# Two-layer trunk with gated FFNs and a latent-attention and pooling mixer

A Trainium2 kernel in raw Bass, and a series of changes to it. Each change is traced through the code, then its result is given.

Each of the two layers runs a gated FFN, a mixer of latent attention and window pooling, and a second FFN. The sync engine streams 99 weight groups a layer through a three-slot ring `raw`. Scalar copies each group into `w_hi`, the remainder is subtracted into `w_lo`, and the tensor engine multiplies in three passes, with fp32 activations split into high and low parts in the same way. Hand-written semaphores order everything: `raw_landed[r]` counts DMA completions, `w_hi_done` and `w_lo_done` count converted groups, and `w_used` frees a slot's converted weights. A load waits on `w_lo_done`, so a slot of `raw` is refilled only after its previous group has been subtracted.

## The inputs

The reference program's inputs, by name, type and shape:

~~~text
x: float32 [1, 256, 1024]
positions: int32 [1, 256]
norm_ffn1: float32 [2, 1024]
ffn1_up: float32 [2, 1024, 5632]
ffn1_down: float32 [2, 2816, 1024]
norm_mix: float32 [2, 1024]
w_in: float32 [2, 1024, 3264]
b_gate: float32 [2, 2048]
pool_maps: float32 [2, 4, 128, 128]
pool_scale: float32 [2, 512]
w_pool_proj: float32 [2, 512, 1024]
q_latent_norm: float32 [2, 384]
w_uq: float32 [2, 384, 1536]
kv_latent_norm: float32 [2, 256]
w_ukv: float32 [2, 256, 2048]
w_attn_proj: float32 [2, 1024, 1024]
w_out: float32 [2, 1024, 1024]
norm_ffn2: float32 [2, 1024]
ffn2_up: float32 [2, 1024, 5632]
ffn2_down: float32 [2, 2816, 1024]
final_norm: float32 [1024]
~~~

## The kernel

This version passes the check below. Parts that the changes do not touch are left out, as marked.

~~~python
import numpy as np
from contextlib import ExitStack
import concourse.bass as bass
from concourse import mybir
F32 = mybir.dt.float32
F32R = mybir.dt.float32r
I32 = mybir.dt.int32
ACT = mybir.ActivationFunctionType
ALU = mybir.AluOpType
AX = mybir.AxisListType
P = 128
S, D, DEPTH = 256, 1024, 2
TB = S // P
KD = D // P
HEADS, NOPE, ROPE, VD = 8, 128, 64, 128
QK = NOPE + ROPE
QR, KVR = 384, 256
WINDOWS = (2, 4, 8, 16)
PG = len(WINDOWS)
RAMP = max(WINDOWS)
POOL = PG * P
FF = 2816
EPS = 1e-6
THETA = 10000.0
SCALE = float(QK) ** -0.5
MASKED = -1e30
CH = 256
NCH = FF // CH
KCH = CH // P
GROUP = 2048
RING = 3
N512 = 512
PAIRS = HEADS // 2
C_POOL, C_Q, C_KV, C_GATE = 0, POOL, POOL + QR, POOL + QR + KVR + ROPE
KVW = KVR + ROPE
FFN_GROUPS = 3 * NCH
M_Q, M_KV, M_POOL, M_G0, M_G1, M_G2, M_MAPS, M_G3 = 0, 2, 4, 6, 8, 10, 12, 13
M_PAIR = 15
M_PP = M_PAIR + 2 * PAIRS
M_AP = M_PP + 2
M_WO = M_AP + 4
MIX_GROUPS = M_WO + 4
MIX0 = FFN_GROUPS
FFN2_0 = FFN_GROUPS + MIX_GROUPS
GROUPS = 2 * FFN_GROUPS + MIX_GROUPS
UPS = (NCH, 1, NCH - 1)
assert GROUPS % RING == 0 and FFN2_0 % RING == 0 and FFN_GROUPS % RING == 0
ROUND = 1.5 * 2.0 ** 23
TWO_PI = (6.28125, float(np.float32(0.0019350051879882812)), 3.0199159819344e-07)
PI_LOW = float(np.nextafter(np.float32(np.pi), np.float32(0)))
ROT_STEPS = 5 + TB + 2 * 8 + 6
QN, QRO, KN, VV = range(4)
PART_ORDER = [(p, part) for p in range(2) for part in (QN, QRO, KN, VV)]
PART_ORDER += [(2, QN), (2, QRO), (2, KN), (3, QN), (3, QRO), (2, VV), (3, KN), (3, VV)]
GU_BANK, TR_BANK = 4, 6
NORM_T_BANK = ((6, 7), (0, 2))
MERGE_T_BANK = ((6, 7), (3, 1))
def shape_constants():
# ... lines 59 to 73 left out
    freq_f = np.tile(freq, 4)[:, None] * np.ones((1, S), np.float32)
    phase_f = np.repeat([quarter, quarter, 0, 0], half)[:, None] * np.ones((1, S), np.float32)
    sign_f = np.repeat([1, 1, -1, 1], half)[:, None] * np.ones((1, S), np.float32)
    freq_t = np.tile(freq, 4 * TB)[None] * np.ones((P, 1), np.float32)
    phase_t = np.tile(np.repeat([quarter, quarter, 0, 0], half), TB)[None] * np.ones((P, 1), np.float32)
    sign_t = np.tile(np.repeat([1, 1, -1, 1], half), TB)[None] * np.ones((P, 1), np.float32)
# ... lines 80 to 86 left out
    def __init__(self, sem, per_layer, first=0):
        self.sem, self.per_layer, self.first = sem, per_layer, first
    def upto(self, layer, n):
        return layer * self.per_layer + (n + self.first)
def trunk(nc, x_in, positions, gains, ffn1_up, ffn1_down, w_in, b_gate, pool_maps, pool_scale,
          w_pool_proj, q_latent_norm, w_uq, kv_latent_norm, w_ukv, w_attn_proj, w_out,
          ffn2_up, ffn2_down, c_ident, c_causal, c_window, c_inv_count, c_rotary, out):
    with ExitStack() as ctx:
        def sb(name, shape, dt=F32):
            return ctx.enter_context(nc.sbuf_tensor(name, shape, dt))
        def sem(name):
            return ctx.enter_context(nc.semaphore(name))
        def event(name, per_layer, first=0):
            return Event(sem(name), per_layer, first)
# ... lines 101 to 124 left out
        psum = ctx.enter_context(nc.psum_tensor("psum", [P, 8, N512], F32))
# ... lines 126 to 138 left out
        def pair(p, part):
            buf = (xT, pair1)[p % 2]
            return buf[:, :, 2 * part:2 * part + 2, :]
        NSQ, NMS, NRS = 0, 2, 4
        LSQ, LMS, LRS = 6, 10, 14
        SMX, SNM, SSUM, SINV = 18, 22, 26, 28
        stat2 = sb("stat2", [P, 2, 16])
        half_neg, neg_one = sb("half_neg", [P, 2]), sb("neg_one", [P, 4])
        table_junk = sb("table_junk", [P, 1])
        pos_col_i, pos_col = sb("pos_col_i", [P, TB], I32), sb("pos_col", [P, TB])
        rotary = gates[:, 0, 0:6 * S].rearrange("p (c n) -> p c n", c=3)
        freq, phase, sign = (rotary[:, i, :] for i in range(3))
        pos_row_i = gates[:, 0, 6 * S:7 * S].bitcast(I32)
        pos_row = gates[:, 0, 7 * S:8 * S]
        product = gates[:, 0, 6 * S:8 * S]
        turns = gates[:, 1, 0:2 * S]
        causal_f = turns[:, 0:P]
        window_f = gates[:, 1, 2 * S:8 * S]
        square_junk = scores[:, :, :].rearrange("p a n -> p (a n)")[:, 0:D]
        ROWS = (slice(0, S), slice(S, 2 * S), slice(2 * S, 2 * S + P), slice(2 * S + P, 3 * S))
        loads_begun = sem("loads_begun")
        raw_landed = [sem(f"raw_landed{i}") for i in range(RING)]
        x_landed = [sem(f"x_landed{t}") for t in range(TB)]
        ident_landed, gain0_landed = sem("ident_landed"), sem("gain0_landed")
        const_landed, out_landed = sem("const_landed"), sem("out_landed")
        gain_landed, latg_landed, bias_landed = sem("gain_landed"), sem("latg_landed"), sem("bias_landed")
        w_hi_done = event("w_hi_done", GROUPS)
        w_lo_done = event("w_lo_done", GROUPS, RING)
        w_used = event("w_used", GROUPS, RING)
        exponent_set, pos_landed = sem("exponent_set"), sem("pos_landed")
        out_rows = sem("out_rows")
        rot_step, rotary_ready = sem("rot_step"), event("rotary_ready", 1)
        QUARTERS = 2 * TB
# ... lines 172 to 208 left out
        ups, downs = (ffn1_up, ffn2_up), (ffn1_down, ffn2_down)
        def blk(t):
            return slice(t * P, (t + 1) * P)
        def flat(v, i):
            return v[:, i].rearrange("p a n -> p (a n)")
        def products(eng, L, ev, i, t, g):
            if t == 0:
                eng.wait_ge(ev.sem, ev.upto(L, i + 1))
            else:
                eng.wait_ge(w_used.sem, w_used.upto(L, g + 1))
        def quarter(s, h, t):
            return QUARTERS * (s - 1) + TB * h + t + 1
        def half(h):
            return slice(h * N512, (h + 1) * N512)
        def part_count(p, part):
            return PART_ORDER.index((p, part)) + 1
# ... lines 225 to 236 left out
        def tr_view(bank):
            return psum[:, bank, :].rearrange("p (k n) -> p k n", k=4)
        def hid_cols(j):
            return slice(KCH * S, 2 * KCH * S) if isinstance(j, int) and j == NCH - 1 else slice(0, KCH * S)
        def gu_group(f, j):
            return f * FFN2_0 + (1 if isinstance(j, int) and j == 0 else 3 * j)
        def part_products(eng, L, p, part):
            products(eng, L, part_done, 2 * p + part // 2, part % 2, MIX0 + M_PAIR + 2 * p + part // 2)
        def banks(b):
            return psum[:, b:b + 2, :].rearrange("p b n -> p (b n)")
        def mix_source(m, L):
            def rows(w, a, k, c0, n):
                return w[L, a * P:(a + k) * P, c0:c0 + n].rearrange("(k p) n -> p k n", p=P)
# ... lines 250 to 279 left out
            def dst(a, b):
                return lambda s: s[:, 0:3 * N512].rearrange("p (k h n) -> p k h n", k=3, n=P)[:, :, 2:4, a:b]
            def src(a, b):
                return lambda s: s[:, 0:6 * QK].rearrange("p (k h n) -> p k h n", k=3, h=2)[:, :, :, a:b]
            h = ROPE // 2
            return [(lambda s: s[:, 0:3 * N512].rearrange("p (k h n) -> p k h n", k=3, n=P)[:, :, 0:2, :], src(0, NOPE)),
                    (dst(0, 2 * h), src(NOPE, QK)),
                    (dst(2 * h, 3 * h), src(NOPE + h, QK)),
                    (dst(3 * h, 4 * h), src(NOPE, NOPE + h))]
        block = ctx.enter_context(nc.Block())
        @block.sync
        def _(sp):
            def load(L, q, r, src, dst=None):
                if dst is None:
                    k, n = src.shape[1:]
                    dst = raw[:, r, 0:k * n].rearrange("p (k n) -> p k n", k=k)
                sp.wait_ge(w_lo_done.sem, w_lo_done.upto(L, RING * q + r + 1 - RING))
                sp.sem_inc(loads_begun, 1)
                sp.dma_start(dst, src).then_inc(raw_landed[r], 16)
            def load_up(L, f, q, r, j, a):
                src = ups[f][L, a * 4 * P:(a + 1) * 4 * P, :].rearrange("(k p) (u n) -> p k u n", p=P, u=2)
                dst = raw[:, r, :].rearrange("p (k u n) -> p k u n", k=4, u=2)
                load(L, q, r, src[:, :, 0, bass.ds(j * CH, CH)], dst[:, :, 0, :])
                sp.dma_start(dst[:, :, 1, :], src[:, :, 1, bass.ds(j * CH, CH)]).then_inc(raw_landed[r], 16)
            def load_down(L, f, q, r, j):
                load(L, q, r, downs[f][L, bass.ds(j * CH, CH), :].rearrange("(k p) n -> p k n", p=P))
            def ffn(L, f):
                q0 = f * FFN2_0 // RING
                load_up(L, f, q0, 0, 0, 0)
                load_up(L, f, q0, 1, 0, 1)
                with nc.sync.Fori(1, NCH) as j:
                    load_up(L, f, q0 + j - 1, 2, j, 0)
                    load_up(L, f, q0 + j, 0, j, 1)
                    load_down(L, f, q0 + j, 1, j - 1)
                load_down(L, f, q0 + NCH - 1, 2, NCH - 1)
            with nc.sync.Fori(0, DEPTH) as L:
                ffn(L, 0)
                for m in range(MIX_GROUPS):
                    load(L, (MIX0 + m) // RING, m % RING, mix_source(m, L))
                ffn(L, 1)
            out_v = out.rearrange("b (t p) d -> p (b t) d", p=P)
            for t in range(TB):
                sp.wait_ge(out_rows, t + 1)
                sp.dma_start(out_v[:, t], xs[:, t, :]).then_inc(out_landed, 16)
            sp.wait_ge(out_landed, 16 * TB)
        @block.gpsimd
        def _(pool):
            def broadcast(dst, src, landed):
                return pool.dma_start(dst, src.to_broadcast(list(dst.shape))).then_inc(landed, 16)
            pool.memset(half_neg[:, :], -0.5).then_inc(exponent_set, 1)
            pool.memset(neg_one[:, :], -1.0).then_inc(exponent_set, 1)
            pool.wait_ge(raw_landed[1], 32)
            pool.dma_start(rotary, c_rotary).then_inc(pos_landed, 16)
            pool.dma_start(pos_row_i, positions[0:1, :].to_broadcast([P, S])).then_inc(pos_landed, 16)
            with nc.allow_non_contiguous_dma(reason="256 positions"):
                pool.dma_start(pos_col_i[:, :], positions.rearrange("b (t p) -> p (b t)", p=P)).then_inc(pos_landed, 16)
            pool.dma_start(causal_f, c_causal).then_inc(const_landed, 16)
            pool.dma_start(window_f, c_window).then_inc(const_landed, 16)
            broadcast(inv_count[:, :], c_inv_count, const_landed)
            with nc.allow_non_contiguous_dma(reason="1024 scales"):
                pool.dma_start(pscale[:, :, :], pool_scale.rearrange("l (g p) -> p l g", p=P)).then_inc(const_landed, 16)
            def rsqrt(dst, src, width, done):
                return pool.tensor_tensor(dst, src, half_neg[:, 0:width], ALU.pow).then_inc(done.sem, 1)
            def norm_rsqrt(L, s):
                for t in range(TB):
                    pool.wait_ge(ms_done.sem, ms_done.upto(L, TB * s + t + 1))
                    rsqrt(stat[:, NRS + t:NRS + t + 1], stat[:, NMS + t:NMS + t + 1], 1, rstd_done)
            step = [0]
            def rot_op(ins):
                step[0] += 1
                ins.then_inc(rot_step, 1)
                pool.wait_ge(rot_step, step[0])
            def scalar(dst, a, c0, op0, c1=None, op1=None):
                if op1 is None:
                    rot_op(pool.tensor_scalar(dst, a, c0, None, op0))
                else:
                    rot_op(pool.tensor_scalar(dst, a, c0, c1, op0, op1))
            def tensor(dst, a, b, op):
                rot_op(pool.tensor_tensor(dst, a, b, op))
            def rotary_angles():
                pool.wait_ge(pos_landed, 16 * 3)
                rot_op(pool.tensor_copy(pos_row, pos_row_i))
                rot_op(pool.tensor_copy(pos_col[:, :], pos_col_i[:, :]))
                tensor(angle[:, 0:S], pos_row, freq[:, 0:S], ALU.mult)
                for t in range(TB):
                    cols = slice(S + t * P, S + (t + 1) * P)
                    tensor(angle[:, cols], freq[:, cols], pos_col[:, t:t + 1].to_broadcast([P, P]), ALU.mult)
                pool.wait_ge(const_landed, 16 * 4)
                pool.wait_ge(ident_landed, 16)
                rot_op(pool.tensor_copy(ident_r[:, :], ident[:, :]))
                rot_op(pool.tensor_copy(causal_r[:, :], causal_f))
                for unit in (1024.0, 1.0):
                    scalar(turns, angle[:, :], 1.0 / (2 * np.pi * unit), ALU.mult, ROUND, ALU.add)
                    scalar(turns, turns, -ROUND, ALU.add)
                    for c in TWO_PI:
                        scalar(product, turns, -c * unit, ALU.mult)
                        tensor(angle[:, :], product, angle[:, :], ALU.add)
                tensor(angle[:, :], angle[:, :], phase, ALU.add)
                scalar(turns, angle[:, :], PI_LOW, ALU.is_gt, -2 * np.pi, ALU.mult)
                tensor(angle[:, :], angle[:, :], turns, ALU.add)
                scalar(angle[:, :], angle[:, :], PI_LOW, ALU.min, -PI_LOW, ALU.max)
                tensor(angle[:, :], angle[:, :], sign, ALU.mult)
                rot_op(pool.tensor_copy(window[:, :], window_f))
            def normalise(L, p):
                row, st = scores[:, p % 2, :], stat2[:, p % 2, :]
                pool.wait_ge(exp_done.sem, exp_done.upto(L, p + 1))
                pool.tensor_tensor(st[:, 12:16], st[:, 8:12], neg_one[:, :], ALU.pow).then_inc(inv_done.sem, 1)
                pool.wait_ge(inv_done.sem, inv_done.upto(L, p + 1))
                for cols, i, n in ((slice(0, 2 * S), 12, S), (slice(2 * S, 3 * S), 14, P)):
                    v = row[:, cols].rearrange("p (h n) -> p h n", h=2)
                    last = pool.tensor_tensor(v, v, st[:, i:i + 2].unsqueeze(2).to_broadcast([P, 2, n]), ALU.mult)
                last.then_inc(prob_done.sem, 1)
            def next_gain(L, s):
                pool.wait_ge(normed.sem, normed.upto(L, quarter(s, 1, TB - 1)))
                broadcast(gain[:, :], gains[bass.ds(L * 3 + s + 1, 1), :], gain_landed)
            pool.wait_ge(exponent_set, 2)
            def opening(L):
                pool.wait_ge(w_hi_done.sem, w_hi_done.upto(L, 1))
                pool.tensor_tensor(w_lo[:, 0, :], raw[:, 0, :], w_hi[:, 0, :].bitcast(F32),
                                   ALU.subtract).then_inc(w_lo_done.sem, 1)
                norm_rsqrt(L, 0)
            def rest(L):
                broadcast(lat_gain[:, 0:QR], q_latent_norm[bass.ds(L, 1), :], latg_landed)
                broadcast(lat_gain[:, QR:QR + KVR], kv_latent_norm[bass.ds(L, 1), :], latg_landed)
                for t in range(TB):
                    broadcast(gates[:, t, :], b_gate[bass.ds(L, 1), :], bias_landed)
                next_gain(L, 0)
                next_gain(L, 1)
                norm_rsqrt(L, 1)
                for i in range(2):
                    pool.wait_ge(lat_ms.sem, lat_ms.upto(L, i + 1))
                    rs = stat[:, LRS + 2 * i:LRS + 2 * i + 2]
                    rsqrt(rs, stat[:, LMS + 2 * i:LMS + 2 * i + 2], 2, lat_rstd)
                    pool.wait_ge(lat_rstd.sem, lat_rstd.upto(L, i + 1))
                    pool.tensor_tensor(rs, rs, stat[:, NRS:NRS + TB], ALU.mult).then_inc(lat_scale.sem, 1)
                for p in range(PAIRS):
                    normalise(L, p)
                next_gain(L, 2)
                norm_rsqrt(L, 2)
            opening(0)
            rotary_angles()
            assert step[0] == ROT_STEPS, step[0]
            with nc.gpsimd.Fori(1, DEPTH) as L:
                rest(L - 1)
                opening(L)
            rest(DEPTH - 1)
            norm_rsqrt(DEPTH, 0)
        @block.scalar
        def _(act):
            def split(L, q, r, m=None, twos=0):
                per_layer = GROUPS // RING + 2 * UPS[r]
                act.wait_ge(raw_landed[r], (L * per_layer + q + 1 + twos) * 16)
                act.wait_ge(w_used.sem, w_used.upto(L, RING * q + r + 1 - RING))
                for dst, src in split_pieces(m):
                    last = act.activation(dst(w_hi[:, r, :]), src(raw[:, r, :]), ACT.Copy)
                last.then_inc(w_hi_done.sem, 1)
            def split_mix(L, m):
                if m < MIX_GROUPS:
                    split(L, (MIX0 + m) // RING, m % RING, m, UPS[m % RING])
                else:
                    r = m - MIX_GROUPS
                    split(L, FFN2_0 // RING, r, None, UPS[r] + 1)
            def high(L, after, n, dst, src, done):
                act.wait_ge(after.sem, after.upto(L, n))
                act.activation(dst, src, ACT.Copy).then_inc(done.sem, 1)
            def squares(L, s):
                for t in range(TB):
                    act.wait_ge(x_ready.sem, x_ready.upto(L, quarter(s, 1, t)))
                    if t:
                        act.wait_ge(sq_done.sem, sq_done.upto(L, TB * s + t))
                    act.activation(square_junk, x[:, t, :], ACT.Square,
                                   accum_out=stat[:, NSQ + t:NSQ + t + 1]).then_inc(sq_done.sem, 1)
            def norm(L, s, h):
                for t in range(TB):
                    high(L, norm_tr, quarter(s, h, t), xT[:, 0, 4 * h:4 * h + 4, blk(t)],
                         tr_view(NORM_T_BANK[h][t]), norm_hi)
            def rstd(t):
                return stat[:, NRS + t:NRS + t + 1]
            def silu(L, f, j):
                if isinstance(j, int) and j == 0:
                    act.wait_ge(rstd_done.sem, rstd_done.upto(L, 2 * TB * f + TB))
                for t in range(TB):
                    products(act, L, gu_done, f * NCH + j, t, gu_group(f, j))
                    act.activation(silu_sb[:, t, :], psum[:, GU_BANK + t, 0:CH], ACT.Silu,
                                   scale=rstd(t)).then_inc(silu_done.sem, 1)
            def hidden(L, f, j):
                high(L, hid_tr, f * NCH + j + 1, small_T[:, 0, hid_cols(j)], psum[:, TR_BANK, :], hid_hi)
            def ffn(L, f):
                q0 = f * FFN2_0 // RING
                u0, u2 = f * UPS[0], f * UPS[2]
                silu(L, f, 0)
                split(L, q0 + 1, 0, None, u0 + 2)
                with nc.scalar.Fori(1, NCH - 1) as j:
                    split(L, q0 + j, 1, None, (f + 1) * UPS[1])
                    hidden(L, f, j - 1)
                    split(L, q0 + j, 2, None, u2 + j + 1)
                    silu(L, f, j)
                    split(L, q0 + j + 1, 0, None, u0 + j + 2)
                j = NCH - 1
                split(L, q0 + j, 1, None, (f + 1) * UPS[1])
                hidden(L, f, j - 1)
                split(L, q0 + j, 2, None, u2 + UPS[2])
                silu(L, f, j)
                if f == 0:
                    split_mix(L, 0)
                hidden(L, f, j)
# ... lines 486 to 505 left out
            def probs(L, p):
                high(L, prob_tr, p + 1, small_T[:, 0, 0:3 * S], banks(0)[:, 0:3 * S], prob_hi)
            def heads_out(L, p):
                high(L, pv_done, p + 1, flat(oT[:, :, 2 * p:2 * p + 2, :], 0), psum[:, 0, :], o_hi)
            def gate(L, c):
                for t in range(TB):
                    g = gates[:, t, c * N512:(c + 1) * N512]
                    act.wait_ge(gate_biased.sem, gate_biased.upto(L, TB * c + t + 1))
                    act.activation(g, g, ACT.Sigmoid).then_inc(gate_sig.sem, 1)
# ... lines 515 to 522 left out
            def latent(L, i):
                for t in range(TB):
                    high(L, lat_tr, 2 * i + t + 1, latT[:, 0, 3 * i:3 * i + 3, blk(t)],
                         psum[:, (4, 2)[i] + t, 0:3 * P].rearrange("p (k n) -> p k n", k=3), lat_hi)
            def mixer(L):
# ... lines 528 to 537 left out
                split_mix(L, 8)
                act.wait_ge(rot_step, ROT_STEPS)
                act.activation(rot[:, :], angle[:, :], ACT.Sin).then_inc(rotary_ready.sem, 1)
                split_mix(L, 9)
# ... lines 542 to 592 left out
                merge_norm(L, 0)
                split_mix(L, 31)
                merge_norm(L, 1)
                split_mix(L, 32)
                split_mix(L, 33)
                split_mix(L, 34)
                norm(L, 2, 0)
            def merge_norm(L, h):
                for t in range(TB):
                    high(L, mrg_tr, TB * h + t + 1, xT[:, 0, 4 * h:4 * h + 4, blk(t)],
                         tr_view(MERGE_T_BANK[h][t]), mrg_hi)
            act.dma_start(ident[:, :], c_ident).then_inc(ident_landed, 16)
            act.dma_start(x[:, 0, :], x_in[0, blk(0), :]).then_inc(x_landed[0], 16)
            act.dma_start(gain[:, :], gains[0:1, :].to_broadcast([P, D])).then_inc(gain0_landed, 16)
            act.dma_start(x[:, 1, :], x_in[0, blk(1), :]).then_inc(x_landed[1], 16)
            act.wait_ge(exponent_set, 1)
            act.activation(table_junk[:, :], half_neg[:, 0:1], ACT.Silu)
            with nc.scalar.Fori(0, DEPTH) as L:
                split(L, 0, 0, None, 1)
                norm(L, 0, 0)
                split(L, 0, 1, None, 1)
                squares(L, 0)
                split(L, 0, 2, None, 1)
                norm(L, 0, 1)
                ffn(L, 0)
                split_mix(L, 1)
                norm(L, 1, 0)
                split_mix(L, 2)
                norm(L, 1, 1)
                squares(L, 1)
                mixer(L)
                split(L, FFN2_0 // RING, 2, None, UPS[2] + 1)
                norm(L, 2, 1)
                squares(L, 2)
                ffn(L, 1)
            squares(DEPTH, 0)
        @block.vector
        def _(dve):
            def mul_add(dst, a, c, b):
                return dve.scalar_tensor_tensor(out=dst, in0=a, scalar=c, in1=b, op0=ALU.mult, op1=ALU.add)
            def times(dst, a, b):
                return dve.tensor_tensor(dst, a, b, ALU.mult)
            def minus(dst, a, b):
                return dve.tensor_tensor(dst, a, b, ALU.subtract)
            def split(L, q, r, m=None):
                dve.wait_ge(w_hi_done.sem, w_hi_done.upto(L, RING * q + r + 1))
                for dst, src in split_pieces(m):
                    last = minus(dst(w_lo[:, r, :]), src(raw[:, r, :]), dst(w_hi[:, r, :].bitcast(F32)))
                last.then_inc(w_lo_done.sem, 1)
            def split_mix(L, m):
                if m < MIX_GROUPS:
                    split(L, (MIX0 + m) // RING, m % RING, m)
                else:
                    split(L, FFN2_0 // RING, m - MIX_GROUPS)
            def low(L, high_done, n, dst, src, hi, done):
                dve.wait_ge(high_done.sem, high_done.upto(L, n))
                minus(dst, src, hi.bitcast(F32)).then_inc(done.sem, 1)
            def update(L, s, h, t):
                y_ready(dve, L, s, h, t)
                bank = 2 * t + h
                mul_add(x[:, t, half(h)], psum[:, bank, :], 1.0 if s == 2 else 0.5,
                        x[:, t, half(h)]).then_inc(x_ready.sem, 1)
                dve.wait_ge(x_ready.sem, x_ready.upto(L, quarter(s, h, t)))
                gained(L, s, h, t)
            def gained(L, s, h, t):
                times(xs[:, t, half(h)], x[:, t, half(h)], gain[:, half(h)]).then_inc(normed.sem, 1)
            def mean_squares(L, s):
                for t in range(TB):
                    dve.wait_ge(sq_done.sem, sq_done.upto(L, TB * s + t + 1))
                    dve.tensor_scalar(stat[:, NMS + t:NMS + t + 1], stat[:, NSQ + t:NSQ + t + 1], 1.0 / D, EPS,
                                      ALU.mult, ALU.add).then_inc(ms_done.sem, 1)
            def norm_low(L, s, h, t):
                low(L, norm_hi, quarter(s, h, t), xT[:, 1, 4 * h:4 * h + 4, blk(t)],
                    tr_view(NORM_T_BANK[h][t]), xT[:, 0, 4 * h:4 * h + 4, blk(t)], norm_lo)
            def rstd(t):
                return stat[:, NRS + t:NRS + t + 1]
            def boundary(L, s, prepare):
                dve.wait_ge(gain_landed, (L * 3 + s) * 16)
                update(L, s, 0, 0)
                update(L, s, 0, 1)
                prepare[0]()
                norm_low(L, s, 0, 0)
                update(L, s, 1, 0)
                norm_low(L, s, 0, 1)
                update(L, s, 1, 1)
                prepare[1]()
                norm_low(L, s, 1, 0)
                norm_low(L, s, 1, 1)
                mean_squares(L, s)
            def hidden_product(L, f, j):
                for t in range(TB):
                    n = (f * NCH + j) * TB + t + 1
                    dve.wait_ge(silu_done.sem, silu_done.upto(L, n))
                    dve.scalar_tensor_tensor(out=act_sb[:, t, :], in0=psum[:, GU_BANK + t, CH:2 * CH], scalar=rstd(t),
                                             in1=silu_sb[:, t, :], op0=ALU.mult, op1=ALU.mult).then_inc(act_done.sem, 1)
            def hidden(L, f, j):
                low(L, hid_hi, f * NCH + j + 1, small_T[:, 1, hid_cols(j)], psum[:, TR_BANK, :],
                    small_T[:, 0, hid_cols(j)], hid_lo)
            def ffn(L, f):
                q0 = f * FFN2_0 // RING
                hidden_product(L, f, 0)
                split(L, q0 + 1, 0)
                with nc.vector.Fori(1, NCH - 1) as j:
                    split(L, q0 + j, 1)
                    hidden(L, f, j - 1)
                    split(L, q0 + j, 2)
                    hidden_product(L, f, j)
                    split(L, q0 + j + 1, 0)
                j = NCH - 1
                split(L, q0 + j, 1)
                hidden(L, f, j - 1)
                split(L, q0 + j, 2)
                hidden_product(L, f, j)
                if f == 0:
                    split_mix(L, 0)
                hidden(L, f, j)
            def gate(L, c):
                for t in range(TB):
                    g = gates[:, t, c * N512:(c + 1) * N512]
                    dve.wait_ge(bias_landed, (L + 1) * 16 * TB)
                    products(dve, L, gate_done, c, t, MIX0 + (M_G0, M_G1, M_G2, M_G3)[c] + 1)
                    mul_add(g, psum[:, t, :], rstd(t), g).then_inc(gate_biased.sem, 1)
# ... lines 715 to 724 left out
            def latent_mean_squares(L, i):
                n = (QR, KVR)[i]
                dve.wait_ge(lat_sq.sem, lat_sq.upto(L, 2 * i + 2))
                dve.tensor_scalar(stat[:, LMS + 2 * i:LMS + 2 * i + 2], stat[:, LSQ + 2 * i:LSQ + 2 * i + 2],
                                  1.0 / n, EPS, ALU.mult, ALU.add).then_inc(lat_ms.sem, 1)
# ... lines 730 to 744 left out
            def latent(L, i):
                for t in range(TB):
                    low(L, lat_hi, 2 * i + t + 1, latT[:, 1, 3 * i:3 * i + 3, blk(t)],
                        psum[:, (4, 2)[i] + t, 0:3 * P].rearrange("p (k n) -> p k n", k=3),
                        latT[:, 0, 3 * i:3 * i + 3, blk(t)], lat_lo)
            def pool_scale_rows(L, i):
                products(dve, L, pool_done, 0, i, MIX0 + M_MAPS)
                src = banks(6)
                if i == 0:
                    sums, means = (v.rearrange("p (g n) -> p g n", g=PG) for v in (src, tmp))
                    times(means[:, :, 0:RAMP], sums[:, :, 0:RAMP], inv_count[:, :, :])
                    last = times(means[:, :, RAMP:], sums[:, :, RAMP:],
                                 inv_count[:, :, RAMP - 1:RAMP].to_broadcast([P, PG, S - RAMP]))
                else:
                    scale = pscale[:, bass.ds(L, 1), :].rearrange("p l g -> p (l g)")
                    last = dve.tensor_tensor(tmp.rearrange("p (g n) -> p g n", g=PG),
                                             src.rearrange("p (g n) -> p g n", g=PG),
                                             scale.unsqueeze(2).to_broadcast([P, PG, S]), ALU.mult)
                last.then_inc(pool_scaled.sem, 1)
            def pool_low(L, i):
                dst = (poolT, mixT)[i]
                low(L, pool_hi, i + 1, flat(dst, 1), tmp, flat(dst, 0), pool_lo)
            def operands(L, p, which, ahead=None):
                for part in which:
                    src = psum[:, 2 + part, :]
                    if part == QRO:
                        part_products(dve, L, p, part)
                        both = src.rearrange("p (h n) -> p h n", h=2)
                        times(both, both, rot_f.unsqueeze(1).to_broadcast([P, 2, S])).then_inc(rope_done.sem, 1)
                    low(L, part_hi, part_count(p, part), flat(pair(p, part), 1), src, flat(pair(p, part), 0), part_lo)
            def maxima(L, p):
# ... lines 776 to 782 left out
            def probs(L, p):
                low(L, prob_hi, p + 1, small_T[:, 1, 0:3 * S], banks(0)[:, 0:3 * S], small_T[:, 0, 0:3 * S], prob_lo)
            def heads_out(L, p):
                o = oT[:, :, 2 * p:2 * p + 2, :]
                low(L, o_hi, p + 1, flat(o, 1), psum[:, 0, :], flat(o, 0), o_lo)
            def gate_a(L, n):
                for t in range(TB):
                    g = gates[:, t, n * N512:(n + 1) * N512]
                    products(dve, L, a_done, n, t, MIX0 + M_PP + n)
                    times(g, g, psum[:, 2 + 2 * n + t, :]).then_inc(a_gated.sem, 1)
# ... lines 793 to 800 left out
            def merge_low(L, h):
                for t in range(TB):
                    low(L, mrg_hi, TB * h + t + 1, xT[:, 1, 4 * h:4 * h + 4, blk(t)],
                        tr_view(MERGE_T_BANK[h][t]), xT[:, 0, 4 * h:4 * h + 4, blk(t)], mrg_lo)
            def mixer(L):
                split_mix(L, 3)
# ... lines 807 to 815 left out
                for t in range(TB):
                    dve.wait_ge(xp_hi.sem, xp_hi.upto(L, t + 1))
                    dve.scalar_tensor_tensor(out=xpt[:, 1, t, :], in0=psum[:, 6 + t, :], scalar=rstd(t),
                                             in1=xpt[:, 0, t, :].bitcast(F32), op0=ALU.mult,
                                             op1=ALU.subtract).then_inc(xp_lo.sem, 1)
                split_mix(L, 8)
                split_mix(L, 9)
# ... lines 823 to 873 left out
                gate_a(L, 1)
                split_mix(L, 27)
                heads_out(L, 3)
                split_mix(L, 28)
                split_mix(L, 29)
                gate_b(L, 0)
                split_mix(L, 30)
                merge_low(L, 0)
                gate_b(L, 1)
                split_mix(L, 31)
                merge_low(L, 1)
                split_mix(L, 32)
            dve.sem_inc(w_lo_done.sem, 1)
            dve.wait_ge(x_landed[0], 16)
            dve.sem_inc(w_lo_done.sem, RING - 1)
            dve.wait_ge(gain0_landed, 16)
            for t in range(TB):
                dve.wait_ge(x_landed[t], 16)
                gained(0, 0, 0, t)
            for t in range(TB):
                gained(0, 0, 1, t)
            dve.sem_inc(x_ready.sem, QUARTERS)
            with nc.vector.Fori(0, DEPTH) as L:
                norm_low(L, 0, 0, 0)
                norm_low(L, 0, 0, 1)
                dve.wait_ge(w_lo_done.sem, w_lo_done.upto(L, 1))
                split(L, 0, 1)
                mean_squares(L, 0)
                split(L, 0, 2)
                norm_low(L, 0, 1, 0)
                norm_low(L, 0, 1, 1)
                ffn(L, 0)
                split_mix(L, 1)
                boundary(L, 1, (lambda: None, lambda: split_mix(L, 2)))
                mixer(L)
                def first_groups():
                    split_mix(L, 33)
                    split_mix(L, 34)
                boundary(L, 2, (first_groups, lambda: split(L, FFN2_0 // RING, 2)))
                ffn(L, 1)
                dve.wait_ge(gain_landed, (L * 3 + 3) * 16)
                for h in range(2):
                    for t in range(TB):
                        update(L, 3, h, t)
            mean_squares(DEPTH, 0)
            dve.wait_ge(norm_tr.sem, norm_tr.upto(DEPTH, quarter(0, 0, TB - 1)))
            for t in range(TB):
                dve.wait_ge(rstd_done.sem, rstd_done.upto(DEPTH, t + 1))
                dve.tensor_scalar(xs[:, t, :], xs[:, t, :], rstd(t), None, ALU.mult).then_inc(out_rows, 1)
        @block.tensor
        def _(pe):
            def passes(dst, a_hi, a_lo, b_hi, b_lo, first, last):
                nc.tensor.matmul(dst, a_hi, b_hi, start=first, stop=False)
                nc.tensor.matmul(dst, a_hi, b_lo, start=False, stop=False)
                return nc.tensor.matmul(dst, a_lo, b_hi, start=False, stop=last)
            def wait(ev, L, n):
                pe.wait_ge(ev.sem, ev.upto(L, n))
            def weights(L, q, r):
                wait(w_lo_done, L, RING * q + r + 1)
                return w_hi[:, r, :], w_lo[:, r, :]
            def mix_weights(L, m):
                return weights(L, (MIX0 + m) // RING, m % RING)
            def tiles(dst, src, count, done=None):
                for k in range(count):
                    last = nc.tensor.transpose(dst[:, k * P:(k + 1) * P], src[:, k * P:(k + 1) * P], ident[:, :])
                if done is not None:
                    last.then_inc(done.sem, 1)
                return last
            def turn_norm(L, s, h, t):
                wait(normed, L, quarter(s, h, t))
                tiles(psum[:, NORM_T_BANK[h][t], :], xs[:, t, half(h)], 4, norm_tr)
            def turn_merged(L, h, t):
                wait(merged, L, TB * h + t + 1)
                tiles(psum[:, MERGE_T_BANK[h][t], :], xs[:, t, half(h)], 4, mrg_tr)
            def project(w, width, bank, a, stat_T, halves, done=None, before=None):
                hi, lo = w
                for t in range(TB):
                    if before is not None:
                        before(t)
                    for k in range(4):
                        cols = slice(k * width, (k + 1) * width)
                        last = passes(psum[:, bank[t], 0:width], stat_T[:, 0, 4 * a + k, blk(t)],
                                      stat_T[:, 1, 4 * a + k, blk(t)], hi[:, cols], lo[:, cols],
                                      first=(a == 0 and k == 0), last=(a == halves - 1 and k == 3))
                    if t == 0 and done is not None:
# ... lines 959 to 961 left out
                def first_half(t):
                    if t == 1:
                        turn_norm(L, s, 1, 0)
                    wait(norm_lo, L, quarter(s, 0, t))
# ... lines 966 to 970 left out
            def turn_hidden(L, f, j):
                for t in range(TB):
                    wait(act_done, L, (f * NCH + j) * TB + t + 1)
                    for k in range(KCH):
                        last = nc.tensor.transpose(psum[:, TR_BANK, k * S + t * P:k * S + (t + 1) * P],
                                                   act_sb[:, t, k * P:(k + 1) * P], ident[:, :])
                last.then_inc(hid_tr.sem, 1)
# ... lines 978 to 995 left out
            def ffn(L, f):
                q0 = f * FFN2_0 // RING
                gu = (GU_BANK, GU_BANK + 1)
                first_product(L, 2 * f, lambda: weights(L, q0, 0), lambda: weights(L, q0, 1), N512, gu, gu_done)
                def chunk(j, between=None):
                    w = weights(L, q0 + j - 1, 2)
                    project(w, N512, gu, 0, xT, 2,
                            before=lambda t: wait(act_done, L, (f * NCH + j - 1) * TB + t + 1))
                    turn_hidden(L, f, j - 1)
                    project(weights(L, q0 + j, 0), N512, gu, 1, xT, 2, gu_done)
                    down(L, f, q0 + j, 1, j - 1, between)
                def turn_last(i):
                    if i == 2:
                        turn_hidden(L, f, NCH - 1)
                def turn_next(i):
                    if i == 3:
                        turn_norm(L, 2 * f + 1, 0, 0)
                chunk(1)
                with nc.tensor.Fori(2, NCH - 1) as j:
                    chunk(j)
                chunk(NCH - 1, turn_last)
                down(L, f, q0 + NCH - 1, 2, NCH - 1, turn_next)
                turn_norm(L, 2 * f + 1, 0, 1)
            def free(L, p, part):
                if p:
                    wait(part_lo, L, part_count(p - 1, part))
# ... lines 1022 to 1033 left out
            def pair_keys(L, p):
# ... lines 1035 to 1043 left out
                def values(w, k):
                    return w[:, k * N512:(k + 1) * N512].rearrange("p (h c n) -> p h c n", h=2, c=2)[:, :, 1, :]
                for t in range(TB):
                    for k in range(2):
                        last = passes(psum[:, 2 + VV, t * S:(t + 1) * S].rearrange("p (h n) -> p h n", h=2),
                                      kvT[:, 0, k, blk(t)], kvT[:, 1, k, blk(t)],
                                      values(hi, k), values(lo, k), first=(k == 0), last=(k == 1))
                last.then_inc(w_used.sem, 1)
            def pair_scores(L, p):
# ... lines 1053 to 1058 left out
                for t, bank, n in ((1, 6, S), (0, 7, P)):
                    for i in range(2):
                        dst = psum[:, bank, i * n:(i + 1) * n]
                        passes(dst, q[:, 0, i, blk(t)], q[:, 1, i, blk(t)], k[:, 0, i, 0:n], k[:, 1, i, 0:n],
                               first=True, last=False)
                        nc.tensor.matmul(dst[:, n - P:n], ident_r[:, :], causal_r[:, :], start=False, stop=False)
# ... lines 1065 to 1090 left out
            def latent(L, i):
                bank, src = ((4, qlat_s), (2, kvlat_s))[i]
                wait(lat_normed, L, i + 1)
                if i:
                    wait(krot_step, L, 4)
                for t in range(TB):
                    tiles(psum[:, bank + t, :], src[:, t, :], 3, lat_tr)
# ... lines 1098 to 1116 left out
            def gate(L, c, m):
                project(mix_weights(L, m), N512, (0, 1), 0, xT, 2)
                project(mix_weights(L, m + 1), N512, (0, 1), 1, xT, 2, gate_done)
# ... lines 1120 to 1177 left out
                def merged_first(t):
                    if t:
                        turn_merged(L, 1, 0)
                    wait(mrg_lo, L, t + 1)
# ... lines 1182 to 1198 left out
_CONSTANTS = ("c_ident", "c_causal", "c_window", "c_inv_count", "c_rotary")
_INS = ("ffn1_up", "ffn1_down", "w_in", "b_gate", "pool_maps", "pool_scale", "w_pool_proj", "q_latent_norm",
        "w_uq", "kv_latent_norm", "w_ukv", "w_attn_proj", "w_out", "ffn2_up", "ffn2_down")
def kernel(**inputs):
# ... lines 1203 to 1210 left out
    args = [nc.dram_tensor(name + "_dram", arrays[name].shape, mybir.dt.from_np(arrays[name].dtype),
                           kind="ExternalInput").ap() for name in names]
    out = nc.dram_tensor("out_dram", arrays["x"].shape, F32, kind="ExternalOutput").ap()
# ... lines 1214 to 1217 left out
~~~

## The check

Each version is built for the chip and then run in the instruction-level simulator with its race detector on. The run must end, and the outputs must be finite and agree with the reference within bounds. A version can fail by a data race (a PSUM bank conflict among them), a semaphore race, a deadlock, NaN or inf, wrong values, a read of memory that it has not written, or a refusal by the build. The simulator fills memory that was never written with NaN and refuses most reads of bytes that still belong to an earlier tile.

## Change 1, to the kernel above

~~~diff
--- before.py
+++ after.py
@@ -289,6 +289,8 @@
         block = ctx.enter_context(nc.Block())
         @block.sync
         def _(sp):
+            for t in range(TB):
+                sp.dma_start(x[:, t, :], x_in[0, blk(t), :]).then_inc(x_landed[t], 16)
             def load(L, q, r, src, dst=None):
                 if dst is None:
                     k, n = src.shape[1:]
@@ -393,12 +395,10 @@
                 pool.wait_ge(normed.sem, normed.upto(L, quarter(s, 1, TB - 1)))
                 broadcast(gain[:, :], gains[bass.ds(L * 3 + s + 1, 1), :], gain_landed)
             pool.wait_ge(exponent_set, 2)
-            def opening(L):
-                pool.wait_ge(w_hi_done.sem, w_hi_done.upto(L, 1))
-                pool.tensor_tensor(w_lo[:, 0, :], raw[:, 0, :], w_hi[:, 0, :].bitcast(F32),
-                                   ALU.subtract).then_inc(w_lo_done.sem, 1)
-                norm_rsqrt(L, 0)
-            def rest(L):
+            norm_rsqrt(0, 0)
+            rotary_angles()
+            assert step[0] == ROT_STEPS, step[0]
+            with nc.gpsimd.Fori(0, DEPTH) as L:
                 broadcast(lat_gain[:, 0:QR], q_latent_norm[bass.ds(L, 1), :], latg_landed)
                 broadcast(lat_gain[:, QR:QR + KVR], kv_latent_norm[bass.ds(L, 1), :], latg_landed)
                 for t in range(TB):
@@ -416,14 +416,7 @@
                     normalise(L, p)
                 next_gain(L, 2)
                 norm_rsqrt(L, 2)
-            opening(0)
-            rotary_angles()
-            assert step[0] == ROT_STEPS, step[0]
-            with nc.gpsimd.Fori(1, DEPTH) as L:
-                rest(L - 1)
-                opening(L)
-            rest(DEPTH - 1)
-            norm_rsqrt(DEPTH, 0)
+                norm_rsqrt(L, 3)
         @block.scalar
         def _(act):
             def split(L, q, r, m=None, twos=0):
@@ -467,6 +460,8 @@
             def ffn(L, f):
                 q0 = f * FFN2_0 // RING
                 u0, u2 = f * UPS[0], f * UPS[2]
+                if f == 0:
+                    split(L, q0, 2, None, u2 + 1)
                 silu(L, f, 0)
                 split(L, q0 + 1, 0, None, u0 + 2)
                 with nc.scalar.Fori(1, NCH - 1) as j:
@@ -602,18 +597,15 @@
                     high(L, mrg_tr, TB * h + t + 1, xT[:, 0, 4 * h:4 * h + 4, blk(t)],
                          tr_view(MERGE_T_BANK[h][t]), mrg_hi)
             act.dma_start(ident[:, :], c_ident).then_inc(ident_landed, 16)
-            act.dma_start(x[:, 0, :], x_in[0, blk(0), :]).then_inc(x_landed[0], 16)
             act.dma_start(gain[:, :], gains[0:1, :].to_broadcast([P, D])).then_inc(gain0_landed, 16)
-            act.dma_start(x[:, 1, :], x_in[0, blk(1), :]).then_inc(x_landed[1], 16)
             act.wait_ge(exponent_set, 1)
             act.activation(table_junk[:, :], half_neg[:, 0:1], ACT.Silu)
             with nc.scalar.Fori(0, DEPTH) as L:
                 split(L, 0, 0, None, 1)
                 norm(L, 0, 0)
                 split(L, 0, 1, None, 1)
+                norm(L, 0, 1)
                 squares(L, 0)
-                split(L, 0, 2, None, 1)
-                norm(L, 0, 1)
                 ffn(L, 0)
                 split_mix(L, 1)
                 norm(L, 1, 0)
@@ -690,6 +682,8 @@
                     small_T[:, 0, hid_cols(j)], hid_lo)
             def ffn(L, f):
                 q0 = f * FFN2_0 // RING
+                if f == 0:
+                    split(L, q0, 2)
                 hidden_product(L, f, 0)
                 split(L, q0 + 1, 0)
                 with nc.vector.Fori(1, NCH - 1) as j:
@@ -883,9 +877,7 @@
                 split_mix(L, 31)
                 merge_low(L, 1)
                 split_mix(L, 32)
-            dve.sem_inc(w_lo_done.sem, 1)
-            dve.wait_ge(x_landed[0], 16)
-            dve.sem_inc(w_lo_done.sem, RING - 1)
+            dve.sem_inc(w_lo_done.sem, RING)
             dve.wait_ge(gain0_landed, 16)
             for t in range(TB):
                 dve.wait_ge(x_landed[t], 16)
@@ -894,14 +886,13 @@
                 gained(0, 0, 1, t)
             dve.sem_inc(x_ready.sem, QUARTERS)
             with nc.vector.Fori(0, DEPTH) as L:
+                split(L, 0, 0)
                 norm_low(L, 0, 0, 0)
                 norm_low(L, 0, 0, 1)
-                dve.wait_ge(w_lo_done.sem, w_lo_done.upto(L, 1))
                 split(L, 0, 1)
-                mean_squares(L, 0)
-                split(L, 0, 2)
                 norm_low(L, 0, 1, 0)
                 norm_low(L, 0, 1, 1)
+                mean_squares(L, 0)
                 ffn(L, 0)
                 split_mix(L, 1)
                 boundary(L, 1, (lambda: None, lambda: split_mix(L, 2)))
~~~

The change issues the `x` loads from sync, moves the first `w_lo` subtraction of each layer from gpsimd to vector, moves the slot 2 split into `ffn`, and folds gpsimd's layer loop. Two things are to be checked: whether `norm_rsqrt(L, 3)` waits for the same `ms_done` counts as the next layer's `norm_rsqrt(L, 0)`, and whether `w_hi_done` and `w_lo_done` still count groups in ring order.

`mean_squares` on vector raises `ms_done` once per row block for `s` = 0, 1 and 2, which is six times a layer. `norm_rsqrt(L, 3)` waits for `ms_done.upto(L, TB * s + t + 1)`, the seventh and eighth counts from layer `L`'s base. Those are the next layer's first two, and after layer 1 they are the two of `mean_squares(DEPTH, 0)`. The wait and the columns `NRS + t` match the next layer's `norm_rsqrt(L, 0)`.

Scalar converts slot 0, slot 1, then slot 2 at the head of `ffn(L, 0)`, then `split(L, q0 + 1, 0, None, u0 + 2)`. Vector subtracts in the same order, waiting in layer 0 for `w_hi_done` at 1, 2, 3 and 4. Both counts rise in ring order, and `f == 0` adds no split to the second FFN. The second half's `norm` and `norm_low`, now ahead of `squares` and `mean_squares`, need from tensor at most `first_product`'s slots 0 and 1, which are split before them. `squares` and `mean_squares` precede the slot 2 split and `silu` follows it, so no circle forms.

Vector seeds `RING` = 3 at once, enough for the first loads' waits of 1, 2 and 3. Each `x_landed[t]` receives 16 from sync's single transfer, so vector's wait for 16 covers the whole block.

Verdict: it passes the check.

Result: the version passed the check.

## Change 2, on top of change 1

~~~diff
--- before.py
+++ after.py
@@ -289,8 +289,6 @@
         block = ctx.enter_context(nc.Block())
         @block.sync
         def _(sp):
-            for t in range(TB):
-                sp.dma_start(x[:, t, :], x_in[0, blk(t), :]).then_inc(x_landed[t], 16)
             def load(L, q, r, src, dst=None):
                 if dst is None:
                     k, n = src.shape[1:]
@@ -330,16 +328,17 @@
                 return pool.dma_start(dst, src.to_broadcast(list(dst.shape))).then_inc(landed, 16)
             pool.memset(half_neg[:, :], -0.5).then_inc(exponent_set, 1)
             pool.memset(neg_one[:, :], -1.0).then_inc(exponent_set, 1)
-            pool.wait_ge(raw_landed[1], 32)
-            pool.dma_start(rotary, c_rotary).then_inc(pos_landed, 16)
-            pool.dma_start(pos_row_i, positions[0:1, :].to_broadcast([P, S])).then_inc(pos_landed, 16)
-            with nc.allow_non_contiguous_dma(reason="256 positions"):
-                pool.dma_start(pos_col_i[:, :], positions.rearrange("b (t p) -> p (b t)", p=P)).then_inc(pos_landed, 16)
-            pool.dma_start(causal_f, c_causal).then_inc(const_landed, 16)
-            pool.dma_start(window_f, c_window).then_inc(const_landed, 16)
-            broadcast(inv_count[:, :], c_inv_count, const_landed)
-            with nc.allow_non_contiguous_dma(reason="1024 scales"):
-                pool.dma_start(pscale[:, :, :], pool_scale.rearrange("l (g p) -> p l g", p=P)).then_inc(const_landed, 16)
+            def load_tables():
+                pool.wait_ge(raw_landed[1], 32)
+                pool.dma_start(rotary, c_rotary).then_inc(pos_landed, 16)
+                pool.dma_start(pos_row_i, positions[0:1, :].to_broadcast([P, S])).then_inc(pos_landed, 16)
+                with nc.allow_non_contiguous_dma(reason="256 positions"):
+                    pool.dma_start(pos_col_i[:, :], positions.rearrange("b (t p) -> p (b t)", p=P)).then_inc(pos_landed, 16)
+                pool.dma_start(causal_f, c_causal).then_inc(const_landed, 16)
+                pool.dma_start(window_f, c_window).then_inc(const_landed, 16)
+                broadcast(inv_count[:, :], c_inv_count, const_landed)
+                with nc.allow_non_contiguous_dma(reason="1024 scales"):
+                    pool.dma_start(pscale[:, :, :], pool_scale.rearrange("l (g p) -> p l g", p=P)).then_inc(const_landed, 16)
             def rsqrt(dst, src, width, done):
                 return pool.tensor_tensor(dst, src, half_neg[:, 0:width], ALU.pow).then_inc(done.sem, 1)
             def norm_rsqrt(L, s):
@@ -395,10 +394,7 @@
                 pool.wait_ge(normed.sem, normed.upto(L, quarter(s, 1, TB - 1)))
                 broadcast(gain[:, :], gains[bass.ds(L * 3 + s + 1, 1), :], gain_landed)
             pool.wait_ge(exponent_set, 2)
-            norm_rsqrt(0, 0)
-            rotary_angles()
-            assert step[0] == ROT_STEPS, step[0]
-            with nc.gpsimd.Fori(0, DEPTH) as L:
+            def rest(L):
                 broadcast(lat_gain[:, 0:QR], q_latent_norm[bass.ds(L, 1), :], latg_landed)
                 broadcast(lat_gain[:, QR:QR + KVR], kv_latent_norm[bass.ds(L, 1), :], latg_landed)
                 for t in range(TB):
@@ -416,6 +412,12 @@
                     normalise(L, p)
                 next_gain(L, 2)
                 norm_rsqrt(L, 2)
+            load_tables()
+            norm_rsqrt(0, 0)
+            rotary_angles()
+            assert step[0] == ROT_STEPS, step[0]
+            with nc.gpsimd.Fori(0, DEPTH) as L:
+                rest(L)
                 norm_rsqrt(L, 3)
         @block.scalar
         def _(act):
@@ -460,8 +462,6 @@
             def ffn(L, f):
                 q0 = f * FFN2_0 // RING
                 u0, u2 = f * UPS[0], f * UPS[2]
-                if f == 0:
-                    split(L, q0, 2, None, u2 + 1)
                 silu(L, f, 0)
                 split(L, q0 + 1, 0, None, u0 + 2)
                 with nc.scalar.Fori(1, NCH - 1) as j:
@@ -597,15 +597,18 @@
                     high(L, mrg_tr, TB * h + t + 1, xT[:, 0, 4 * h:4 * h + 4, blk(t)],
                          tr_view(MERGE_T_BANK[h][t]), mrg_hi)
             act.dma_start(ident[:, :], c_ident).then_inc(ident_landed, 16)
+            act.dma_start(x[:, 0, :], x_in[0, blk(0), :]).then_inc(x_landed[0], 16)
             act.dma_start(gain[:, :], gains[0:1, :].to_broadcast([P, D])).then_inc(gain0_landed, 16)
+            act.dma_start(x[:, 1, :], x_in[0, blk(1), :]).then_inc(x_landed[1], 16)
             act.wait_ge(exponent_set, 1)
             act.activation(table_junk[:, :], half_neg[:, 0:1], ACT.Silu)
             with nc.scalar.Fori(0, DEPTH) as L:
                 split(L, 0, 0, None, 1)
                 norm(L, 0, 0)
                 split(L, 0, 1, None, 1)
+                squares(L, 0)
+                split(L, 0, 2, None, 1)
                 norm(L, 0, 1)
-                squares(L, 0)
                 ffn(L, 0)
                 split_mix(L, 1)
                 norm(L, 1, 0)
@@ -682,8 +685,6 @@
                     small_T[:, 0, hid_cols(j)], hid_lo)
             def ffn(L, f):
                 q0 = f * FFN2_0 // RING
-                if f == 0:
-                    split(L, q0, 2)
                 hidden_product(L, f, 0)
                 split(L, q0 + 1, 0)
                 with nc.vector.Fori(1, NCH - 1) as j:
@@ -877,7 +878,9 @@
                 split_mix(L, 31)
                 merge_low(L, 1)
                 split_mix(L, 32)
-            dve.sem_inc(w_lo_done.sem, RING)
+            dve.sem_inc(w_lo_done.sem, 1)
+            dve.wait_ge(x_landed[0], 16)
+            dve.sem_inc(w_lo_done.sem, RING - 1)
             dve.wait_ge(gain0_landed, 16)
             for t in range(TB):
                 dve.wait_ge(x_landed[t], 16)
@@ -890,9 +893,10 @@
                 norm_low(L, 0, 0, 0)
                 norm_low(L, 0, 0, 1)
                 split(L, 0, 1)
+                mean_squares(L, 0)
+                split(L, 0, 2)
                 norm_low(L, 0, 1, 0)
                 norm_low(L, 0, 1, 1)
-                mean_squares(L, 0)
                 ffn(L, 0)
                 split_mix(L, 1)
                 boundary(L, 1, (lambda: None, lambda: split_mix(L, 2)))
~~~

The change returns the `x` loads to the scalar queue, the slot 2 split to the layer loop and the staged seeding of `w_lo_done`, and wraps gpsimd's table loads in `load_tables`. Two things are to be checked: whether the `w_lo_done` seeds and the wait on `x_landed[0]` let every first load start, and whether `load_tables` issues every transfer before `rotary_angles` waits on `pos_landed` and `const_landed`.

Vector adds 1 to `w_lo_done`, waits for `x_landed[0]` at 16, then adds `RING - 1` = 2. In layer 0 sync's first loads of slots 0, 1 and 2 wait for 1, 2 and 3. The DMA that raises `x_landed[0]` stands second in scalar's queue, with no wait before it, so the seed reaches 3 and all three loads start. Every printed increment of `w_lo_done` is vector's, so no printed line of another engine meets these waits early.

`load_tables()` is called ahead of `norm_rsqrt(0, 0)` and `rotary_angles()`. It issues three transfers on `pos_landed` and four on `const_landed`, giving the 48 and 64 that `rotary_angles` awaits. Its own wait, `raw_landed[1]` at 32, is met by the two DMAs of slot 1's first `load_up`, which needs only the seed.

Slot 2 is split once per engine. Scalar runs `squares(L, 0)`, `split(L, 0, 2, None, 1)`, `norm(L, 0, 1)`; vector runs `mean_squares(L, 0)`, `split(L, 0, 2)`, then `norm_low` for the second half. The orders agree, and in layer 0 `w_hi_done` stands at 3 when vector subtracts slot 2.

Verdict: it passes the check.

Result: the version passed the check.

## Change 3, to the kernel above

~~~diff
--- before.py
+++ after.py
@@ -289,6 +289,8 @@
         block = ctx.enter_context(nc.Block())
         @block.sync
         def _(sp):
+            for t in range(TB):
+                sp.dma_start(x[:, t, :], x_in[0, blk(t), :]).then_inc(x_landed[t], 16)
             def load(L, q, r, src, dst=None):
                 if dst is None:
                     k, n = src.shape[1:]
~~~

The change makes the sync engine load both row blocks of `x` from `x_in` before its weight loads, incrementing `x_landed[t]` by 16 each. Two things are to be checked: whether a wait for 16 on `x_landed[t]` proves that all of `x[:, t, :]` has landed, and whether every DMA write to `x` is ordered against other writes and reads of it.

Sync now adds 16 to each `x_landed[t]`, and scalar's two `act.dma_start` calls on `x` remain and add 16 each, so the count ends at 32. Vector still waits for 16. The Trainium skill's page "DMA: Bandwidth & Descriptors" says that with two DMAs in flight on one semaphore, early engine completions of one can fill the count of the other. Sixteen can thus be eight engines counted twice, with the remaining partitions not landed.

Sync issues its write of `x[:, 0, :]` with no wait before it. Scalar issues its write of the same 128 partitions and 1024 columns after the `ident` DMA, also with no wait. The two lie on different queues, and the same page says that only a waited completion semaphore orders one DMA after another. No wait on `x_landed[0]` stands between them, so two unordered writes hit the same bytes.

Both copy the same rows of `x_in`, so that overlap alone leaves equal bytes on a chip; the count of 16 is what lets vector read unlanded rows there. The write overlap is met first, because scalar's increments can fill the count of `x_landed[0]` only after scalar has issued its write of `x[:, 0, :]`.

Verdict: it fails with a data race.

Result: the version failed with a data race.

~~~text
RaceCondition: Single-core race (core 0)
WRITE(x) without proper synchronization with prior op WRITE(x) that updates x_landed0 to 16, but this WRITE only waited on x_landed0 >= 0. Both are SDMA packets (numbered per (queue, engine) ring, over the whole run, in the order their producers registered them): prior is packets on HWDGE queue of SP (qSPDynamicHW) engines 0,1,2,3,4,5,6,7,8,9,10,11,12,13,14,15 (#0 on engine 0); current is packets on HWDGE queue of Activation (qActDynamicHW) engines 0,1,2,3,4,5,6,7,8,9,10,11,12,13,14,15 (#1 on engine 0): different DMA queues, and nothing but a waited semaphore orders packets across queues. Reme [cut]
[cut]
~~~
